# A change to a kernel

A Trainium2 kernel in Tile for eight cores. Each change is traced through the code before it is run; then its result is given, and at the end why.

## The inputs

From the reference program:

~~~python
D_MODEL = 1024
BATCH = 1
SEQ = 512
DEPTH = 2
GRID_W = 64
CTX_LEN = 256
ATTN_HEADS = 8
ATTN_KV_HEADS = 2
Q_PER_KV = ATTN_HEADS // ATTN_KV_HEADS
HEAD_DIM = 64
ATTN_WIDTH = ATTN_HEADS * HEAD_DIM
KV_WIDTH = ATTN_KV_HEADS * HEAD_DIM
Q_BLOCK = 128
ROPE_THETA = 10000.0
ATTN_SCALE = HEAD_DIM ** -0.5
SSD_INNER = D_MODEL // 2
SSD_HEAD_DIM = 64
SSD_HEADS = SSD_INNER // SSD_HEAD_DIM
SSD_GROUPS = 2
SSD_STATE = 128
SSD_CONV = 5
SSD_CHUNK = 128
SSD_CONV_CH = SSD_INNER + 2 * SSD_GROUPS * SSD_STATE
CM_CH = D_MODEL // 2
CM_KERNEL = 31
N_BRANCH = 3
EPS = 1e-6
IN_SPLITS = (ATTN_WIDTH, KV_WIDTH, KV_WIDTH, ATTN_WIDTH,
             SSD_CONV_CH, 2 * SSD_HEADS, SSD_INNER,
             2 * CM_CH, CM_CH,
             N_BRANCH * D_MODEL)
IN_COLS = (2 * ATTN_WIDTH + 2 * KV_WIDTH + SSD_CONV_CH + 2 * SSD_HEADS + SSD_INNER
           + 3 * CM_CH + N_BRANCH * D_MODEL)
kernel_name = "hybrid_gated_attn_ssd_conformer_block"
~~~

The reference program's inputs, by name, type and shape, before any split over the cores:

~~~text
x: bfloat16 [1, 512, 1024]
c: bfloat16 [1, 1024]
ctx: bfloat16 [1, 256, 1024]
c_ctx: bfloat16 [1024]
w_mod: bfloat16 [2, 1024, 3072]
b_mod: bfloat16 [2, 3072]
norm_w: bfloat16 [2, 1024]
w_in: bfloat16 [2, 1024, 7440]
q_norm_w: bfloat16 [2, 64]
k_norm_w: bfloat16 [2, 64]
ssd_conv_w: bfloat16 [2, 5, 1024]
ssd_conv_b: bfloat16 [2, 1024]
ssd_A_log: bfloat16 [2, 2, 8]
ssd_dt_bias: bfloat16 [2, 2, 8]
ssd_D: bfloat16 [2, 8]
ssd_norm_w: bfloat16 [2, 512]
cm_conv_w: bfloat16 [2, 31, 512]
cm_conv_b: bfloat16 [2, 512]
cm_ln_w: bfloat16 [2, 512]
cm_ln_b: bfloat16 [2, 512]
w_br_attn: bfloat16 [2, 512, 1024]
w_br_ssd: bfloat16 [2, 512, 1024]
w_br_conv: bfloat16 [2, 512, 1024]
b_gate: bfloat16 [2, 3, 1024]
w_out: bfloat16 [2, 1024, 1024]
final_norm_w: bfloat16 [1024]
~~~

## The kernel

This version passes the check below. Parts that the changes do not touch are left out, as marked.

~~~python
import numpy as np
import ml_dtypes
import concourse.bass as bass
from concourse import mybir
F32 = mybir.dt.float32
F16 = mybir.dt.float16
BF = mybir.dt.bfloat16
AF = mybir.ActivationFunctionType
OP = mybir.AluOpType
AX = mybir.AxisListType
GROUPS = [list(range(8))]
EPS = 1e-6
CORE = ("core_a", "core_b", "hbm")
NBC, NQA, NXS, NGD = 0, 96, 224, 352
ECOLS = 418
LCOLS = 128
GC = 384
NWG = 3
R_NORM, R_MOD, R_C, R_CT = 0, 8, 11, 19
NROWA = 27
R_CN, R_CX, R_CM = 0, 3, 6
R_BN, R_BX, R_BM, R_QK = 22, 23, 24, 25
R_LW, R_LB, R_SW, R_BG = 26, 30, 34, 38
NROW = 62
def input_shard_spec():
    return {
        "w_mod": (None, None, CORE),
        "b_mod": (None, CORE),
        "cm_conv_w": (None, None, CORE),
        "cm_conv_b": (None, CORE),
        "ssd_A_log": (None, None, CORE),
        "ssd_dt_bias": (None, None, CORE),
        "ssd_D": (None, CORE),
    }
def _tables():
# ... lines 36 to 61 left out
    b16 = np.concatenate(
        [np.eye(128), np.full((128, 128), 1.0 / 512), id2, np.tile((up - 1.0) * 1e30, (1, 4)), np.tile((lo - 1.0) * 1e30, (1, 4))], axis=1
# ... lines 64 to 66 left out
def kernel(tc, ins, outs):
    nc = tc.nc
    V, A, T, G = nc.vector, nc.scalar, nc.tensor, nc.gpsimd
# ... lines 70 to 76 left out
    with ExitStack() as es:
# ... lines 78 to 80 left out
        P = es.enter_context(tc.sbuf_pool(name="const", bufs=1))
        Wk = es.enter_context(tc.sbuf_pool(name="work", bufs=1))
        PS = es.enter_context(tc.psum_pool(name="ps", bufs=1))
        def sb(shape, dt, name, bufs=1, tag=None):
            return Wk.tile(shape, dt, name=name, tag=tag or name, bufs=bufs)
        turn = [0, 0, 0]
        def bank(b, dt=F32, n=1, name="ps"):
            turn[2] += 1
            return PS.tile([128, n * (512 if dt == F32 else 1024)], dt, name=f"{name}_{turn[2]}", bufs=1, offset=2048 * b)
        def psb(dt=F32, name="pb"):
            turn[0] += 1
            return bank(2 * (turn[0] % 2), dt, 2, name)
        def psb2(name="pb"):
            turn[0] += 1
            return [bank(2 * (turn[0] % 2) + h, F32, 1, name) for h in range(2)]
        def psf(h=None, name="pf"):
            return bank(4, F32, 2, name) if h is None else bank(4 + h, F32, 1, name)
        def pss(dt=F32, cols=512, name="psm"):
            turn[1] += 1
            return bank(6 + turn[1] % 2, dt, 1, name)
        dma = nc.sync.dma_start
        stga = [P.tile([NROWA, 128], BF, name=f"stga{l}") for l in range(2)]
        stage2 = P.tile([NROW, 2, 128], BF, name="stage2")
        V.memset(stage2[:].rearrange("p l c -> p (l c)"), 0.0)
        stage = [stage2[:, l, :] for l in range(2)]
        c16 = P.tile([128, 768], F16, name="c16")
        cb16 = P.tile([128, 1344], BF, name="cb16")
        c32 = P.tile([128, 1538], F32, name="c32")
        def stage_head(l, dma):
            s = stga[l]
            if l == 0:
                dma(out=s[R_C : R_C + 8, :], in_=ins["c"][0].rearrange("(a b) -> a b", b=128))
                dma(out=s[R_CT : R_CT + 8, :], in_=ins["c_ctx"][:].rearrange("(a b) -> a b", b=128))
        def stage_mod(l, dma):
            s = stga[l]
            dma(out=s[R_MOD : R_MOD + 3, :], in_=ins["b_mod"][l].rearrange("(a b) -> a b", b=128))
            dma(out=s[R_NORM : R_NORM + 8, :], in_=ins["norm_w"][l].rearrange("(a b) -> a b", b=128))
# ... lines 118 to 120 left out
            def dma(out, in_):
                loads.append(dict(out=out, in_=in_))
            def taps(r, n, w, cols, src):
                o = s[r : r + n, :, :].rearrange("j l (t c) -> j l t c", t=2)
                i = src[:, 0 : 2 * n, :].rearrange("l (j t) c -> j l t c", t=2)
                for l in range(2):
                    dma(o[:, l, :, cols], i[:, l])
                dma(s[r + n : r + n + 1, :, cols], src[:, 2 * n : 2 * n + 1, :].rearrange("l j c -> j l c"))
            def vec(r, cols, src):
                dma(s[r : r + 1, :, cols], src.unsqueeze(0))
            def rows(r, n, src):
                dma(s[r : r + n, :, :], src.rearrange("l (a b) -> a l b", b=128))
# ... lines 133 to 151 left out
        scal = P.tile([128, 12], BF, name="scal")
        def load_scal(dma):
            dma(out=scal[:, 0:4], in_=ins["ssd_A_log"].rearrange("l a b -> (l a b)").partition_broadcast(128))
            dma(out=scal[:, 4:8], in_=ins["ssd_dt_bias"].rearrange("l a b -> (l a b)").partition_broadcast(128))
            dma(out=scal[:, 8:10], in_=ins["ssd_D"].rearrange("l b -> (l b)").partition_broadcast(128))
        wmod, winE, winL, wbr, wout = {}, {}, {}, {}, {}
        xin = P.tile([128, 6, 1024], BF, name="xin", tag="wbr")
        xob = P.tile([96, 1024], BF, name="xob", tag="xob")
        def gate_load(t, src):
            V.tensor_copy(t, src)
        def load_wmod(l):
            wmod[l] = P.tile([128, 8, 384], BF, name=f"wmod{l}", tag="wmod")
            dma(out=wmod[l][:], in_=ins["w_mod"][l].rearrange("(k p) c -> p k c", p=128))
        def wpiece(t, l, dst, off, n):
            dma(out=t[:, :, dst : dst + n], in_=ins["w_in"][l][:, bass.ds(off, n)].rearrange("(k p) c -> p k c", p=128))
        p64, g64, g128 = pid * 64, grp * 64, grp * 128
        def load_winE(l, after=None):
            t = winE[l] = P.tile([128, 8, ECOLS], BF, name=f"winE{l}", tag="winE")
            if after is not None:
                gate_load(t[:, 0, 0:1], after)
            wpiece(t, l, NBC, pid * 32 + 1792, 32)
            wpiece(t, l, NBC + 32, pid * 32 + 2048, 32)
            wpiece(t, l, NBC + 64, pid * 32 + (pid // 2) * 64 - grp * 192 + 512, 32)
        def load_winE2(l, after=None):
            t = winE[l]
            if after is not None:
                gate_load(t[0:32, 0, NXS : NXS + 1], after)
            wpiece(t, l, NXS, p64 + 1280, 64)
            wpiece(t, l, NXS + 64, p64 + 2320, 64)
            wpiece(t, l, NQA, p64, 64)
            wpiece(t, l, NQA + 64, p64 + 768, 64)
            wpiece(t, l, NGD, p64 + 3856, 64)
            wpiece(t, l, NGD + 64, pid + 2304, 1)
            wpiece(t, l, NGD + 65, pid + 2312, 1)
        def load_winL(l, after=None):
            t = winL[l] = P.tile([128, 8, LCOLS], BF, name=f"winL{l}", tag="winL")
            if after is not None:
                gate_load(t[:, 0, 0:1], after)
            wpiece(t, l, 0, p64 + 2832, 64)
            wpiece(t, l, 64, p64 + 3344, 64)
        def load_wg(l, i, after=None):
            t = P.tile([128, 8, GC], BF, name="wg", tag="wg", bufs=NWG)
            if after is not None:
                gate_load(t[0:32, 0, 0:1], after)
            j = 3 * i
            while j < 3 * i + 3:
                m = min(3 * i + 3 - j, 8 - j % 8)
                c = 4368 + 1024 * (2, 1, 0)[j // 8] + 128 * (j % 8)
                o = 128 * (j - 3 * i)
                dma(out=t[:, :, o : o + 128 * m], in_=ins["w_in"][l][:, c : c + 128 * m].rearrange("(k p) c -> p k c", p=128))
                j += m
            return t
        def load_wbr(l, branches):
            if l not in wbr:
                wbr[l] = P.tile([128, 3, 4, 1024], BF, name=f"wbr{l}", tag="wbr")
            for b in branches:
                nm = ("w_br_attn", "w_br_ssd", "w_br_conv")[b]
                dma(out=wbr[l][:, b, :, :], in_=ins[nm][l].rearrange("(k p) c -> p k c", p=128))
        def load_wout(l, hs=(0, 1), after=None):
            if l not in wout:
                wout[l] = P.tile([128, 8, 1024], BF, name=f"wout{l}", tag="wout")
            for h in hs:
                if after is not None:
                    gate_load(wout[l][0:32, 4 * h, 0:1], after)
                dma(out=wout[l][:, 4 * h : 4 * h + 4, :], in_=ins["w_out"][l][512 * h : 512 * h + 512, :].rearrange("(k p) c -> p k c", p=128))
# ... lines 217 to 225 left out
        def load_x(t):
            if t < 4:
                dma(out=xin[:, t, :], in_=ins["x"][0][t * 128 : (t + 1) * 128, :])
            else:
                dma(out=xin[:, t, :], in_=ins["ctx"][0][(t - 4) * 128 : (t - 3) * 128, :])
# ... lines 231 to 245 left out
        def const(v, name):
            t = P.tile([128, 1], F32, name=name)
            V.memset(t[:], v)
            return t
# ... lines 250 to 253 left out
        o1024 = P.tile([128, 1], BF, name="o1024")
        V.memset(o1024[:], 1.0 / 1024)
        def rsqrt(out, src, shape, mul, eps, tmp):
            V.tensor_scalar(tmp, src, mul, eps, OP.mult, OP.add)
            G.tensor_tensor(out, tmp, nhalf[0 : shape[0], :].to_broadcast(shape), OP.pow)
        bufN = P.tile([128, 392], F16, name="bufN")
        raw = P.tile([128, 768], F16, name="raw")
        bufX = P.tile([128, 392], F16, name="bufX")
        bufM = P.tile([128, 416], F16, name="bufM")
        for t in (bufN, bufX, bufM):
            V.memset(t[:], 0.0)
        qT = P.tile([65, 768], F16, name="qT")
        kT = P.tile([65, 768], F16, name="kT")
        V.memset(kT[64:65, :], 1.0)
        vrow = P.tile([128, 6, 128], F16, name="vrow")
        V.memset(vrow[:], 1.0)
        def prep_a(l, d):
            pp = pss(BF, 1024, name="paps")
            nr = NROWA if l == 0 else R_C
            T.transpose(pp[:, 0:nr], stga[l][0:nr, :], idb[0:nr, 0:nr])
            d["pa"] = P.tile([128, NROWA], F32, name=f"pa{l}")
            V.tensor_copy(d["pa"][:, 0:nr], pp[:, 0:nr])
        def prep(l, d):
            pp = pss(BF, 1024, name="pvps")
            T.transpose(pp[:, 0:NROW], stage[l], idb[0:NROW, 0:NROW])
            V.tensor_copy(d["pv"][:], pp[:, 0:NROW])
        def prep2(l, d):
            pv = d["pv"]
            wqk = P.tile([128, 1], F32, name="wqk", tag="wqk", bufs=2)
            V.tensor_scalar(wqk[0:64, :], pv[0:64, R_QK : R_QK + 1], 0.125, None, OP.mult)
            V.tensor_copy(wqk[64:128, :], pv[64:128, R_QK : R_QK + 1])
            pw = P.tile([128, 128], F16, name="pw", tag="pw", bufs=1)
            V.tensor_scalar(pw[:], perm16, wqk[:], None, OP.mult)
            an = an4[:, 2 * l : 2 * l + 2]
            hbg = P.tile([128, 24], F32, name="hbg", tag="hbg", bufs=2)
            V.tensor_scalar(hbg[:], pv[:, R_BG : R_BG + 24], 0.5, None, OP.mult)
            dtb = P.tile([128, 2], F32, name="dtb", tag="dtb", bufs=2)
            V.tensor_copy(dtb[:], scal[:, 4 + 2 * l : 6 + 2 * l])
            dsk = P.tile([128, 1], F32, name="dsk", tag="dsk", bufs=2)
            V.tensor_scalar(dsk[:], scal[:, 8 + l : 9 + l], 2.0**-6, None, OP.mult)
            pv2 = P.tile([128, 25], F32, name="pv2", tag="pv2", bufs=2)
# ... lines 295 to 297 left out
            dN = P.tile([128, 3, 128], BF, name="dN", tag="dN")
            dX = P.tile([128, 3, 128], BF, name="dX", tag="dX")
            dM = P.tile([128, 16, 128], BF, name="dM", tag="dM")
            def diag(eng, t, r, k):
                for p_, w_ in ((0, pv), (1, pv2)):
                    eng.tensor_tensor(
                        t[:, :, 64 * p_ : 64 * p_ + 64], id2.unsqueeze(1).to_broadcast([128, k, 64]),
                        w_[:, r : r + k].unsqueeze(2).to_broadcast([128, k, 64]), OP.mult,
                    )
# ... lines 307 to 309 left out
            sw = P.tile([64, 2, 4], F32, name="sw", tag="sw", bufs=2)
            V.tensor_copy(sw[0:64, 0, :], pv[0:64, R_SW : R_SW + 4])
            V.tensor_copy(sw[0:64, 1, :], pv[64:128, R_SW : R_SW + 4])
            d.update(pv2=pv2, sw=sw, dN=dN, dX=dX, dM=dM, pw=pw, an=an, hbg=hbg, dtb=dtb, dsk=dsk, wqk=wqk)
        sc = P.tile([128, 8, 4], F16, name="sc")
        def mod_mm(l, d, mp, copy):
            for k in range(8):
                T.matmul(mp[0:4, 0:384], lhsT=sc[:, k, :], rhs=wmod[l][:, k, :], start=(k == 0), stop=(k == 7))
            d["ms"] = sb([4, 384], F32, "ms", tag="rq")
            copy(d["ms"][:], mp[0:4, 0:384])
        def mod_send(l, d, mt, mall, cc, sem):
# ... lines 321 to 323 left out
            ml = P.tile([128, 3, 2], F32, name=f"ml{l}")
# ... lines 325 to 335 left out
        def mod_post(l, d):
            mv = d["mall"][:].rearrange("p r (a b) -> p (r a) b", b=2)
            Am = P.tile([128, 2, 8], F32, name=f"Am{l}")
            Sh = P.tile([128, 2, 8], F32, name=f"Sh{l}")
            nw = d["pa"][:, R_NORM : R_NORM + 8]
            for w in range(2):
                V.scalar_tensor_tensor(Am[:, w, :], mv[:, 8:16, w], 1.0, nw, OP.add, OP.mult)
                V.tensor_copy(Sh[:, w, :], mv[:, 0:8, w])
            d.update(Am=Am, Sh=Sh)
        def gate_cols(d):
            mv = d["mall"][:].rearrange("p r (a b) -> p (r a) b", b=2)
            g2 = sb([128, 8, 96], F16, "g2", tag="gB")
            V.tensor_scalar(g2[:, :, 0:64], mv[:, 16:24, 0].unsqueeze(2).to_broadcast([128, 8, 64]), 0.5, None, OP.mult)
            d["g2"] = g2
        def gate_rows(d):
            gp = psf(0, "gp")
            for k in range(8):
                T.matmul(gp[64 * (k // 4) : 64 * (k // 4) + 64, 128 * (k % 4) : 128 * (k % 4) + 128], lhsT=d["g2"][:, k, 0:64], rhs=id16, start=True, stop=True)
            gb = P.tile([128, 512], F32, name="gb", tag="wmod")
            A.activation(gb[:], gp[:, 0:512], AF.Copy)
            d["gb"] = gb
        D0, D1 = ({"pv": P.tile([128, NROW], F32, name=f"pv{l}")} for l in range(2))
        prep_a(0, D0)
        pv0 = D0["pa"]
        A.preload_act_table_set("natural_log_exp_and_others")
        th = sb([128, 16], F32, "th")
        A.activation(th[:], pv0[:, R_C : R_C + 16], AF.Exp, scale=-1.0)
        V.tensor_scalar(th[:], th[:], 1.0, None, OP.add)
        V.reciprocal(th[:], th[:])
        V.tensor_tensor(th[:], th[:], pv0[:, R_C : R_C + 16], OP.mult)
        scv = sc[:].rearrange("p k (h w) -> p h w k", h=2)
        thv = th[:].rearrange("p (w k) -> p w k", w=2)
        V.tensor_copy(scv[:, 0], thv)
        V.tensor_tensor(scv[:, 1], thv, scv[:, 0], OP.subtract)
        mall0, mall1 = (P.tile([128, 8, 6], F32, name=f"mall{l}") for l in range(2))
        hT = [P.tile([128, 4, 768], F16, name=f"hT{h}", tag=f"hT{h}") for h in range(2)]
        ss = sb([128, 6], F32, "ss")
        rs = sb([128, 6], F32, "rs")
        xn = P.tile([128, 6, 1024], F16, name="xn", tag="xn")
        xps = [bank(b, F16, 1, "xtp") for b in (2, 3, 0, 1)]
        def square(t):
            sqj = sb([128, 1024], BF, "sqj", tag="f3", bufs=2)
            if t % 2:
                V.scalar_tensor_tensor(sqj[:], xin[:, t, :], 1.0, xin[:, t, :], OP.mult, OP.mult, accum_out=ss[:, t : t + 1])
            else:
                A.activation(sqj[:], xin[:, t, :], AF.Square, accum_out=ss[:, t : t + 1])
        def rstd(t):
            u = slice(t, t + 2)
            A.activation(rs[:, u], ss[:, u], AF.Ln, scale=1.0 / 1024, bias=epst[:])
            A.activation(rs[:, u], rs[:, u], AF.Exp, scale=-0.5)
        def normal(t):
            V.tensor_scalar(xn[:, t, :], xin[:, t, :], rs[:, t : t + 1], None, OP.mult)
        def xtrans(t):
            for k in range(8):
                if t < 4:
                    o = xps[k // 2][:, 512 * (k % 2) + 128 * t : 512 * (k % 2) + 128 * t + 128]
                else:
                    o = cps[k // 4][:, 256 * (k % 4) + 128 * (t - 4) : 256 * (k % 4) + 128 * (t - 3)]
                T.transpose(o, xn[:, t, 128 * k : 128 * k + 128], id16)
        square(0)
        square(1)
        rstd(0)
        normal(0)
        normal(1)
        square(2)
        square(3)
        square(5)
        with tc.collective(replica_groups=GROUPS, shared_outs=[mall0[:]], sems=1) as cc:
            mod_mm(0, D0, pss(name="modp"), lambda o, i: A.activation(o, i, AF.Copy))
            xtrans(0)
            mod_send(0, D0, pss(name="modt"), mall0, cc, cc.sems[0])
        load_winL(0, D0["ml"][:, 0, 0:1])
        for kw in rest[18:]:
            dma(**kw)
        load_winE2(0)
        xtrans(1)
        rstd(2)
        square(4)
        normal(2)
        normal(3)
        rstd(4)
        normal(4)
        A.activation(xn[:, 5, :], xin[:, 5, :], AF.Copy, scale=rs[:, 5:6])
        cps = [pss(F16, 1024, "ctp") for _ in range(2)]
        for t in range(2, 6):
            xtrans(t)
        mod_post(0, D0)
        Am, Sh_ = D0["Am"], D0["Sh"]
        def to_h(on_act, k, w):
            n_ = (512, 256)[w]
            src = (xps[k // 2], cps[k // 4])[w]
            i = src[:, n_ * (k % (2, 4)[w]) :][:, 0:n_]
            o = hT[k // 4][:, k % 4, 512 * w : 512 * w + n_]
            if on_act:
                A.activation(o, i, AF.Identity, bias=Sh_[:, w, k : k + 1], scale=Am[:, w, k : k + 1])
            else:
                V.tensor_scalar(o, i, Am[:, w, k : k + 1], Sh_[:, w, k : k + 1], OP.mult, OP.add)
        for k in range(8):
            to_h(k // 2 % 2, k, 0)
        for k in range(8):
            to_h(k // 4, k, 1)
        an4 = P.tile([128, 4], F32, name="an4")
        A.activation(an4[:], scal[:, 0:4], AF.Exp)
        V.tensor_scalar(an4[:], an4[:], -1.0, None, OP.mult)
        hO = P.tile([128, 8, 96], F16, name="hO", tag="hO")
        for h in range(2):
            G.tensor_copy(hO[:, 4 * h : 4 * h + 4, 0:64], hT[h][:, :, bass.ds(pid * 64, 64)])
            G.tensor_copy(hO[:, 4 * h : 4 * h + 4, 64:96], hT[h][:, :, bass.ds(pid * 32 + 512, 32)])
        def comm(l, n, extra):
            d1 = sb([128, 8, n], F16, "d1")
            d2 = sb([64, 8, n], F16, "d2")
            d3 = sb([64, 8, n], F16, "d3")
            rcv = P.tile([96, 8, 768], F16, name=f"rcv{l}", tag="xn")
            block = tc.collective(replica_groups=GROUPS, shared_outs=[rcv[:], d1[:], d2[:], d3[:]] + [t[:] for t in extra], sems=4 + len(extra))
            return d1, d2, d3, rcv, block, block.__enter__()
        def layer(l, d, hx, hc_, n, ho, midA, midB, midC, window):
            last = l == 1
            pv = d["pv"]
            nl = 512 if last else 768
            nch = 4 if last else 6
            def proj(W, c0, M, c=True, ps=None, ks=range(8)):
                ps = psb2(name="pj") if ps is None else ps
                for k in ks:
                    T.matmul(ps[0][0:M, 0:512], lhsT=W[:, k, c0 : c0 + M], rhs=hx(k), start=(k == 0), stop=(k == 7))
                    if c:
                        T.matmul(ps[1][0:M, 0:256], lhsT=W[:, k, c0 : c0 + M], rhs=hc_(k), start=(k == 0), stop=(k == 7))
                return ps
            def conv_steps(ps, dg, buf, steps, k, off):
                for i in steps:
                    j, o, c, w = (i, 0, 0, 256) if i < k else (i - k, off, 256, 128)
                    T.matmul(ps[:, c : c + w], lhsT=dg[:, j, :], rhs=buf[:, o + j : o + j + w], start=(j == 0), stop=(j == k - 1))
            def conv_silu(dg, buf, out, row):
                ps = pss(name="cv")
                conv_steps(ps, dg, buf, range(6), 3, 260)
                for p_, b_ in ((0, pv), (1, d["pv2"])):
                    hs = slice(64 * p_, 64 * p_ + 64)
                    A.activation(out[:, p_:768:2], ps[hs, 0:384], AF.Silu, bias=b_[hs, row : row + 1])
            def xc(ap512):
                return ap512.rearrange("p (s f) -> p s f", s=8)
            def pieces(ap):
                yield xc(ap[:, 0:512]), slice(0, 64)
                if not last:
                    yield xc(ap[:, 512:768]), slice(64, 96)
            E_, L_ = winE[l], winL[l]
            s1 = sb([128, 8, n], F16, "s1")
            s2 = sb([64, 8, n], F16, "s2")
            s3 = sb([64, 8, n], F16, "s3")
            d1, d2, d3, rcv, block, cc = d["comm"]
            def exchange(j, dst, src):
                inc = cc.remote_dma_broadcast_einops(dst[:], src[:], remote_sem=cc.sems[j], rearrange="R p S f -> S p R f")
                cc.wait_inc(cc.sems[j], inc, acquire=[dst[:]])
            gt = sb([128, 24, n], F16, "gt")
            wgt = d["wg"]
            def gates(slot):
                q = d["slots"].get(slot)
                if q is None:
                    return
                wt = wgt[q]
                gp = psf(q % 2, "gatep")
                for t in range(3):
                    for k in range(8):
                        T.matmul(gp[:, 128 * t : 128 * t + n], lhsT=wt[:, k, 128 * t : 128 * t + 128], rhs=ho[:, k, 0:n], start=(k == 0), stop=(k == 7))
                if q + NWG < 8 and slot not in ("a", "b"):
                    wgt.append(load_wg(l, q + NWG))
                V.scalar_tensor_tensor(
                    gt[:, 3 * q : 3 * q + 3, :],
                    gp[:, 0:384].rearrange("p (t f) -> p t f", f=128)[:, :, 0:n],
                    0.5,
                    d["hbg"][:, 3 * q : 3 * q + 3].unsqueeze(2).to_broadcast([128, 3, n]),
                    OP.mult,
                    OP.add,
                )
            def rstd_cols(sq_, w_, eps, name):
                mp = pss(name=name + "p")
                for r in range(8):
                    T.matmul(mp[0:n, 0:1], lhsT=sq_(r), rhs=w_, start=(r == 0), stop=(r == 7))
                rr = sb([96, 1], F32, name + "c")
                rsqrt(rr[0:n, :], mp[0:n, 0:1], [n, 1], 1.0, eps, rr[0:n, :])
                return rr
            def rstd_bcast(rr, name):
                rb = pss(name=name + "b")
                T.matmul(rb[:, 0:n], lhsT=rr[0:n, :].to_broadcast([n, 128]), rhs=id32[0:n, 0:n], start=True, stop=True)
                return rb
            def rstd_rows(sq_, w_, eps, name):
                return rstd_bcast(rstd_cols(sq_, w_, eps, name), name)
            for x_ in "abc":
                gates(x_)
            ps, psg = psb2(name="pj"), [psf(0, "pg"), psf(1, "pg")]
            if not last:
                for w, f, n_ in ((0, hx, 512), (1, hc_, 256)):
                    for ks in (range(4), range(4, 8)):
                        for W, c0, M, o in ((E_, NBC, 96, ps), (L_, 0, 128, psg)):
                            for k in ks:
                                T.matmul(o[w][0:M, 0:n_], lhsT=W[:, k, c0 : c0 + M], rhs=f(k), start=(k == 0), stop=(k == 7))
                    if w == 0:
                        prep(0, d)
                        prep2(0, d)
            for ks in (range(4), range(4, 8)) if last else ():
                proj(E_, NBC, 96, ps=ps, ks=ks)
                proj(L_, 0, 128, c=False, ps=psg, ks=ks)
            pa_, pb_ = ps
            snd = sb([96, 768], F16, "snd")
            A.activation(bufN[0:64, 1:257], pa_[0:64, 0:512:2], AF.Copy)
            V.tensor_copy(bufN[64:128, 261:389], pb_[0:64, 1:256:2])
            A.activation(bufN[0:64, 261:389], pb_[0:64, 0:256:2], AF.Copy)
            V.tensor_copy(bufN[64:128, 1:257], pa_[0:64, 1:512:2])
            V.tensor_copy(snd[64:96, 0:512], pa_[64:96, 0:512])
            V.tensor_copy(snd[64:96, 512:768], pb_[64:96, 0:256])
            A.preload_act_table_set("silu_and_others")
            tg = sb([64, 768], F16, "tg")
            segs = ((0, 512, 0),) if last else ((0, 512, 0), (512, 256, 272))
            for b, (c0, w, o) in enumerate(segs):
                A.activation(tg[:, c0 : c0 + w], psg[b][64:128, 0:w], AF.Tanh, scale=0.5)
                for h in range(2):
                    e = o + 8 - h
                    V.scalar_tensor_tensor(
                        bufM[64 * h : 64 * h + 64, e : e + w // 2], tg[:, c0 + 1 - h : c0 + w : 2], 1.0, psg[b][0:64, 1 - h : w : 2], OP.add, OP.mult
                    )
            conv_silu(d["dN"], bufN, snd[0:64, :], R_BN)
            inc = cc.remote_dma_broadcast_einops(rcv[:], snd[:], remote_sem=cc.sems[2], repeat="R p f -> S p R f")
            cc.wait_inc(cc.sems[2], inc, acquire=[rcv[:]])
            d["loads"](snd[0:32, 0:1])
            ps = proj(E_, NXS, 128)
            zs = sb([64, 768], F16, "zs")
            if not last:
                A.activation(zs[:, 512:768], ps[1][64:128, 0:256], AF.Silu)
            for h in range(2):
                V.tensor_copy(bufX[64 * h : 64 * h + 64, 1:257], ps[0][0:64, h:512:2])
            A.activation(zs[:, 0:512], ps[0][64:128, 0:512], AF.Silu)
            for h in range(2):
                V.tensor_copy(bufX[64 * h : 64 * h + 64, 261:389], ps[1][0:64, h:256:2])
            ps = proj(E_, NQA, 128, c=not last)
            gas = sb([64, 768], F16, "gas")
            if not last:
                A.activation(gas[:, 512:768], ps[1][64:128, 0:256], AF.Silu)
            V.tensor_copy(raw[0:64, 0:512], ps[0][0:64, 0:512])
            A.activation(gas[:, 0:512], ps[0][64:128, 0:512], AF.Silu)
            if not last:
                V.tensor_copy(raw[0:64, 512:768], ps[1][0:64, 0:256])
            xsT = sb([64, 768], F16, "xsT")
            conv_silu(d["dX"], bufX, xsT, R_BX)
            ps = proj(E_, NGD, 66)
            def piece(c0, j, w=768):
                return rcv[c0 : c0 + 32, bass.ds(grp * 4 + j, 1), 0:w].rearrange("p a f -> p (a f)")
            BT = sb([128, 768], F16, "BT")
            CT = sb([128, 768], F16, "CT")
            vT = sb([64, 768], F16, "vT")
            for j in range(2):
                V.tensor_copy(raw[64 + 32 * j : 96 + 32 * j, :], piece(64, j))
            for j in range(4):
                V.tensor_copy(BT[32 * j : 32 * j + 32, :], piece(0, j))
            for j in range(4):
                G.tensor_copy(CT[32 * j : 32 * j + 32, 0:nl], piece(32, j, nl))
            for j in range(2):
                G.tensor_copy(vT[32 * j : 32 * j + 32, :], piece(64, 2 + j))
            dtT = sb([66, 768], F32, "dtT")
            sq = sb([128, 768], F16, "sq", tag="E", bufs=2)
            A.activation(sq[:], raw[:], AF.Square, scale=1.0 / 16)
            A.preload_act_table_set("natural_log_exp_and_others")
            A.activation(dtT[64:66, 0:512], ps[0][64:66, 0:512], AF.Copy)
            if not last:
                V.tensor_copy(s1[64:128, :, 64:96], xc(ps[1][0:64, 0:256]))
            A.activation(dtT[64:66, 512:768], ps[1][64:66, 0:256], AF.Copy)
            V.tensor_copy(s1[64:128, :, 0:64], xc(ps[0][0:64, 0:512]))
            cvm = psf(0, "cvm")
            nst = 16 if last else 32
            conv_steps(cvm, d["dM"], bufM, range(0, 6), 16, 272)
            dp = pss(name="dtp")
            for c in range(6):
                T.transpose(dp[:, 2 * c : 2 * c + 2], dtT[64:66, 128 * c : 128 * c + 128], id32[64:66, 64:66])
            conv_steps(cvm, d["dM"], bufM, range(6, nst), 16, 272)
            dx = sb([128, 6, 2], F32, "dx")
            V.tensor_tensor(dx[:], dp[:, 0:12].rearrange("p (c d) -> p c d", d=2), d["dtb"][:].unsqueeze(1).to_broadcast([128, 6, 2]), OP.add)
            de = sb([128, 6, 2], F32, "de")
            V.scalar_tensor_tensor(de[:], dx[:], -1.0, dx[:], OP.mult, OP.min)
            A.activation(de[:], de[:], AF.Exp)
            A.activation(de[:], de[:], AF.Ln, bias=one1[:])
            t1 = sb([128, 512], F32, "t1", bufs=2, tag="f3")
            t2 = sb([128, 512], F32, "t2", bufs=2, tag="f3")
            wqk = d["wqk"][:]
            V.scalar_tensor_tensor(t1[:], raw[:, 0:512], wqk, cos, OP.mult, OP.mult)
            dt = sb([128, 6, 2], F32, "dt")
            V.scalar_tensor_tensor(dt[:], dx[:], 0.0, de[:], OP.max, OP.add)
            a = sb([128, 6, 2], F32, "a")
            V.tensor_tensor(a[:], dt[:], d["an"].unsqueeze(1).to_broadcast([128, 6, 2]), OP.mult)
            ap2 = sb([128, 2, 6, 2], F16, "ap2")
            V.tensor_copy(ap2[:, 0], a[:])
            V.tensor_tensor(ap2[:, 1], a[:], ap2[:, 0], OP.subtract)
            midA()
            mp = psb(name="qkms")
            T.matmul(mp[:, 0:512], lhsT=blk, rhs=sq[:, 0:512], start=True, stop=True)
            T.matmul(mp[:, 512:768], lhsT=blk, rhs=sq[:, 512:768], start=True, stop=True)
            pp = pss(name="perm")
            T.matmul(pp[:, 0:512], lhsT=d["pw"][:], rhs=raw[:, 0:512], start=True, stop=True)
            rq = sb([128, 768], F32, "rq")
            A.activation(rq[:], mp[:, 0:768], AF.Ln, bias=epst[:])
            A.activation(rq[:], rq[:], AF.Exp, scale=-0.5)
            cp = pss(name="cum")
            for r in range(2):
                T.matmul(cp[:, 6 * r : 6 * r + 6], lhsT=tri[r], rhs=a[:, :, r], start=True, stop=True)
            T.matmul(cp[:, 12:24], lhsT=one32, rhs=a[:].rearrange("p c d -> p (c d)"), start=True, stop=True)
            for p_, b_ in ((0, pv), (1, d["pv2"])):
                hs = slice(64 * p_, 64 * p_ + 64)
                for c0, c1, e0, e1 in ((0, 256, 0, 64), (256, 384, 64, 96))[: 1 if last else 2]:
                    V.tensor_scalar(
                        s1[0:64, :, e0 + p_ : e1 : 2], cvm[hs, c0:c1].rearrange("p (s f) -> p s f", s=8), 0.5, b_[hs, R_BM : R_BM + 1], OP.mult, OP.add
                    )
            exchange(0, d1, s1)
            if last:
                d["loads2"](s1[0:32, 0, 63:64])
            ncum = sb([128, 2, 6], F32, "ncum")
            V.tensor_scalar(ncum[:].rearrange("p a b -> p (a b)"), cp[:, 0:12], -1.0, None, OP.mult)
            tot = sb([128, 6, 2], F32, "tot")
            V.tensor_copy(tot[:].rearrange("p a b -> p (a b)"), cp[:, 12:24])
            wd = sb([128, 6, 2], F32, "wd")
            V.tensor_tensor(wd[:], tot[:], ncum[:].rearrange("p d c -> p c d"), OP.add)
            eA, Em, aps = [], [], []
            for r in range(2):
                ap = psb(name="abc")
                for c in range(nch):
                    for p in range(2):
                        T.matmul(
                            ap[:, 128 * c : 128 * c + 128], lhsT=ap2[:, p, c, r : r + 1].to_broadcast([128, 128]), rhs=trih[r],
                            start=(c % 4 == 0 and p == 0), stop=False, skip_group_check=True,
                        )
                e_ = sb([128, 768], F16, "eA", bufs=2)
                A.activation(e_[:, 0:nl], ap[:, 0:nl], AF.Exp)
                eA.append(e_)
                aps.append(ap)
            A.activation(wd[:], wd[:], AF.Exp, bias=ln6[:])
            et = sb([128, 6, 2], F32, "et")
            A.activation(et[:], tot[:], AF.Exp)
            V.tensor_tensor(t2[:], pp[:, 0:512], sin, OP.mult)
            V.tensor_tensor(t1[:], t1[:], t2[:], OP.add)
            V.tensor_tensor(qT[0:64, 0:512], t1[0:64, :], rq[0:64, 0:512], OP.mult)
            V.tensor_tensor(kT[0:64, 0:512], t1[64:128, :], rq[64:128, 0:512], OP.mult)
            if not last:
                V.scalar_tensor_tensor(qT[0:64, 512:768], raw[0:64, 512:768], wqk[0:64, :], rq[0:64, 512:768], OP.mult, OP.mult)
            V.scalar_tensor_tensor(kT[0:64, 512:768], raw[64:128, 512:768], wqk[64:128, :], rq[64:128, 512:768], OP.mult, OP.mult)
            V.tensor_tensor(wd[:], wd[:], dt[:], OP.mult)
            for r in range(2):
                ap = aps[r]
                T.matmul(ap[:, 0:512], lhsT=idb, rhs=mk[r], start=False, stop=True, skip_group_check=True)
                if not last:
                    T.matmul(ap[:, 512:768], lhsT=idb, rhs=mk[r][:, 0:256], start=False, stop=True, skip_group_check=True)
                m = sb([128, 768], F16, f"m{r}")
                for c in range(nch):
                    A.activation(m[:, 128 * c : 128 * c + 128], ap[:, 128 * c : 128 * c + 128], AF.Exp, bias=ncum[:, r, c : c + 1])
                Em.append(m)
            nm = sb([128, 6], F32, "nm")
            def smax(t):
                sp = psb(name="sp")
                T.matmul(sp[:, 0:512], lhsT=qT[0:64, 128 * t : 128 * t + 128], rhs=kT[0:64, 0:512], start=True, stop=True)
                T.matmul(sp[:, 512:768], lhsT=qT[0:64, 128 * t : 128 * t + 128], rhs=kT[0:64, 512:768], start=True, stop=True)
                V.tensor_reduce(nm[:, t : t + 1], sp[:, 0:768], AX.X, OP.max, negate=True)
            gates(0)
            smax(0)
            gates(1)
            smax(1)
            smax(2)
            midB()
            bp = pss(F16, 1024, name="bp")
            for c in range(6):
                T.transpose(bp[:, 128 * c : 128 * c + 128], BT[:, 128 * c : 128 * c + 128], id16)
            Br = sb([128, 768], F16, "Br")
            A.activation(Br[:], bp[:, 0:768], AF.Copy)
            xp = pss(F16, 1024, name="xp")
            for c in range(6):
                T.transpose(xp[:, 64 * c : 64 * c + 64], xsT[:, 128 * c : 128 * c + 128], id16[0:64, 0:64])
            xrow = sb([128, 6, 64], F16, "xrow")
            xpv = xrow[:]
            A.activation(xrow[:].rearrange("p c f -> p (c f)"), xp[:, 0:384], AF.Copy)
            smax(3)
            if not last:
                sp = pss(name="spc")
                for t in range(2):
                    T.matmul(sp[:, 256 * t : 256 * t + 256], lhsT=qT[0:64, 512 + 128 * t : 640 + 128 * t], rhs=kT[0:64, 512:768], start=True, stop=True)
                V.tensor_reduce(nm[:, 4:6], sp[:, 0:512].rearrange("p (a b) -> p a b", b=256), AX.X, OP.max, negate=True)
            cbp = psb(name="cbp")
            for c in range(nch):
                T.matmul(cbp[:, 128 * c : 128 * c + 128], lhsT=BT[:, 128 * c : 128 * c + 128], rhs=CT[:, 128 * c : 128 * c + 128], start=True, stop=True)
            cb = sb([128, 768], F16, "cb", tag="E", bufs=2)
            A.activation(cb[:, 0:nl], cbp[:, 0:nl], AF.Copy, scale=2.0**-6)
            np_ = psb(name="nmp")
            for t in range(nch):
                T.transpose(np_[0:1, 128 * t : 128 * t + 128], nm[:, t : t + 1], id32)
            A.activation(qT[64:65, 0:nl], np_[0:1, 0:nl], AF.Copy)
            xd = sb([128, 2, 6, 64], F16, "xd")
            xw = sb([128, 6, 2, 64], F16, "xw")
            for r in range(2):
                V.tensor_tensor(xw[:, :, r, :], xpv, wd[:, :, r].unsqueeze(2).to_broadcast([128, 6, 64]), OP.mult)
                G.tensor_tensor(xd[:, r, 0:nch, :], xpv[:, 0:nch, :], dt[:, 0:nch, r].unsqueeze(2).to_broadcast([128, nch, 64]), OP.mult)
            midC(cc)
            PT = P.tile([128, 6, 768], F16, name="PT", tag="xn")
            def scores(s):
                w = 768 if (s >= 4 and not last) else 512
                sp = psb(name="st")
                T.matmul(sp[:, 0:512], lhsT=kT[0:65, 128 * s : 128 * s + 128], rhs=qT[0:65, 0:512], start=True, stop=True)
                if w == 768:
                    T.matmul(sp[:, 512:768], lhsT=kT[0:65, 128 * s : 128 * s + 128], rhs=qT[0:65, 512:768], start=True, stop=True)
                A.activation(PT[:, s, 0:w], sp[:, 0:w], AF.Exp)
            scores(0)
            dp = psf(name="dst") if last else psb(name="dst")
            for c in range(6):
                T.matmul(dp[:, 128 * c : 128 * c + 128], lhsT=Br[:, 128 * c : 128 * c + 128], rhs=xw[:, c, :, :].rearrange("p d f -> p (d f)"), start=True, stop=True)
            S = sb([128, 6, 2, 64], F32, "S", bufs=2, tag="f3")
            dsv = dp[:, 0:768].rearrange("p (c d f) -> p c d f", d=2, f=64)
            V.memset(S[:, 4, 0, :], 0.0)
            V.memset(S[:, 5, 1, :], 0.0)
            fo, bo = (4, 5, 0, 1, 2, 3), (5, 4, 3, 2, 1, 0)
            for i in range(5):
                for r, o in ((0, fo), (1, bo)):
                    u, v = o[i], o[i + 1]
                    V.scalar_tensor_tensor(S[:, v, r, :], S[:, u, r, :], et[:, u, r : r + 1], dsv[:, u, r, :], OP.mult, OP.add)
            Sh = sb([128, 6, 2, 64], F16, "Sh")
            G.tensor_copy(Sh[:], S[:])
            vc = d1[0:64]
            mp = pss(name="mean")
            for r in range(8):
                T.matmul(mp[:, 0:n], lhsT=o512h[0:64, :], rhs=vc[:, r, :], start=(r == 0), stop=(r == 7))
            dc = sb([64, 8, n], F16, "dc")
            V.tensor_tensor(dc[:], vc, mp[0:64, 0:n].unsqueeze(1).to_broadcast([64, 8, n]), OP.subtract)
            sqc = sb([64, 8, n], BF, "sqc")
            G.tensor_tensor(sqc[:], dc[:], dc[:], OP.mult)
            for r in range(2):
                V.tensor_tensor(Em[r][:, 0:nl], Em[r][:, 0:nl], cb[:, 0:nl], OP.mult)
                G.tensor_tensor(eA[r][:, 0:nl], CT[:, 0:nl], eA[r][:, 0:nl], OP.mult)
            gsh = sb([128, 4, n], F16, "gsh")
            d1v = d1[:].rearrange("p (a b) f -> p a b f", b=2)
            for h in range(2):
                G.tensor_copy(gsh[64 * h : 64 * h + 64], d1v[64:128, :, h, :])
            gates(2)
            scores(1)
            vp = pss(F16, 1024, name="vp")
            for c in range(6):
                T.transpose(vp[:, 64 * c : 64 * c + 64], vT[:, 128 * c : 128 * c + 128], id16[0:64, 0:64])
            V.tensor_copy(vrow[:, :, 0:64], vp[:, 0:384].rearrange("p (c f) -> p c f", f=64))
            scores(2)
            gates(3)
            scores(3)
            gates(4)
            if not last:
                window()
            scores(4)
            gates(5)
            scores(5)
            yp = psb(name="yp")
            for c in range(nch):
                cs = slice(128 * c, 128 * c + 128)
                terms = [(xd[:, 0, c, :], Em[0][:, cs]), (xd[:, 1, c, :], Em[1][:, cs])]
                if c != 4:
                    terms.append((Sh[:, c, 0, :], eA[0][:, cs]))
                if c != 5:
                    terms.append((Sh[:, c, 1, :], eA[1][:, cs]))
                for i, (x_, m_) in enumerate(terms):
                    T.matmul(yp[0:64, cs], lhsT=x_, rhs=m_, start=(i == 0), stop=(i == len(terms) - 1))
            yt = sb([64, 768], F16, "yt")
            V.scalar_tensor_tensor(yt[:, 0:nl], xsT[:, 0:nl], d["dsk"][0:64, :], yp[0:64, 0:nl], OP.mult, OP.add)
            for (v, sl), (z, _) in zip(pieces(yt[:]), pieces(zs[:])):
                V.tensor_tensor(s3[:, :, sl], v, z, OP.mult)
            exchange(3, d3, s3)
            if not last:
                gate_load(wbr[0][0:32, 0, 0, 0:1], s3[0:32, 0, 0:1])
                load_wbr(0, (0,))
            rlc = rstd_cols(lambda r: sqc[:, r, :], o512[0:64, 0:1], EPS, "rl")
            op = psb2(name="op")
            if not last:
                for s in (4, 5):
                    T.matmul(op[1][:, 0:256], lhsT=vrow[:, s, :], rhs=PT[:, s, 512:768], start=(s == 4), stop=(s == 5))
            for s in range(6):
                T.matmul(op[0][:, 0:512], lhsT=vrow[:, s, :], rhs=PT[:, s, 0:512], start=(s == 0), stop=(s == 5))
            rl = rstd_bcast(rlc, "rl")
            rc = sb([64, 768], F32, "rc", bufs=2, tag="f3")
            og = sb([64, 768], F32, "og", bufs=2, tag="f3")
            if not last:
                V.tensor_tensor(og[:, 512:768], op[1][0:64, 0:256], gas[:, 512:768], OP.mult)
                A.activation(rc[:, 512:768], op[1][64:128, 0:256], AF.Ln)
            A.activation(rc[:, 0:512], op[0][64:128, 0:512], AF.Ln)
            rls = sb([64, n], F32, "rls")
            V.tensor_copy(rls[:], rl[0:64, 0:n])
            dcv = dc[:].rearrange("p (a b) f -> p a b f", b=2)
            dn = sb([128, 4, n], F16, "dn")
            for h in range(2):
                G.tensor_tensor(dn[64 * h : 64 * h + 64], dcv[:, :, h, :], rls[:].unsqueeze(1).to_broadcast([64, 4, n]), OP.mult)
            V.tensor_tensor(og[:, 0:512], op[0][0:64, 0:512], gas[:, 0:512], OP.mult)
            A.activation(rc[:, 0:nl], rc[:, 0:nl], AF.Exp, scale=-1.0)
            for (v, sl), (z, _) in zip(pieces(og[:]), pieces(rc[:])):
                V.tensor_tensor(s2[:, :, sl], v, z, OP.mult)
            exchange(1, d2, s2)
            block.__exit__(None, None, None)
            if last:
                load_wout(1, (1,), s2[0:32, 0, 0:1])
            if not last:
                load_wout(0, (0, 1), s2[0:32, 0, 0:1])
                D1["wg"] = [load_wg(1, 0, s2[0:32, 0, 0:1])]
            d3v = d3[:].rearrange("p (a b) f -> p a b f", b=2)
            un = sb([128, 4, n], F16, "un")
            sqs = sb([128, 8, n], BF, "sqs", tag="sqc")
            V.tensor_tensor(sqs[0:64], d3[:], d3[:], OP.mult)
            for h, e_ in ((0, V), (1, G)):
                w_ = d["sw"][:, h, :].unsqueeze(2).to_broadcast([64, 4, n])
                e_.tensor_tensor(un[64 * h : 64 * h + 64], d3v[:, :, h, :], w_, OP.mult)
            gates(6)
            gates(7)
            gates("d")
            if not last:
                D1["wg"].append(load_wg(1, 1, s2[0:32, 0, 0:1]))
                load_winE(1)
                load_winL(1)
            A.preload_act_table_set("silu_and_others")
            rc2 = rstd_cols(lambda r: sqs[0:64, r, :], o512[0:64, 0:1], EPS * 2.0**-12, "rl2")
            uc = sb([128, 4, n], F16, "uc")
            for k in range(4):
                A.activation(uc[:, k, :], dn[:, k, :], AF.Silu, bias=pv[:, R_LB + k : R_LB + k + 1], scale=pv[:, R_LW + k : R_LW + k + 1])
            A.activation(gsh[:], gsh[:], AF.Silu)
            A.activation(gt[:, 8:16, :], gt[:, 8:16, :], AF.Tanh)
            A.activation(gt[:, 0:8, :], gt[:, 0:8, :], AF.Tanh)
            def branch(wt, u, alloc, name, ts_=range(8)):
                ps = alloc(name=name)
                for t in ts_:
                    o = 128 * (t - ts_[0])
                    for k in range(4):
                        T.matmul(ps[:, o : o + n], lhsT=wt(k)[:, 128 * t : 128 * t + 128], rhs=u[:, k, :], start=(k == 0), stop=(k == 3))
                return ps[:, 0 : 128 * len(ts_)].rearrange("p (t f) -> p t f", f=128)[:, :, 0:n]
            yT = sb([128, 8, n], F16, "yT")
            yc = sb([128, 8, n], F16, "yc", tag="tg")
            ts = sb([128, 8, n], F16, "ts", tag="snd")
            halves = (range(0, 4), range(4, 8))
            d2v = d2[:].rearrange("p (a b) f -> p a b f", b=2)
# ... lines 865 to 867 left out
            A.activation(gt[:, 16:24, :], gt[:, 16:24, :], AF.Tanh)
            A.preload_act_table_set("natural_log_exp_and_others")
            if not last:
                mod_post(1, D1)
            V.tensor_tensor(uc[:], uc[:], gsh[:], OP.mult)
# ... lines 873 to 890 left out
        def loads0(src):
            gate_load(c32[0:32, 2:3], src)
            dma(out=c32[:, 2:], in_=d_f32[:, 2:])
            dma(out=cb16[:, 320:], in_=d_b16[:, 320:])
            stage_mod(1, dma)
            D0["wg"] += [load_wg(0, i, src) for i in range(0, NWG)]
            dma(out=xob[0:64, :], in_=ins["x"][0][bass.ds(pid * 64, 64), :])
            dma(out=xob[64:96, :], in_=ins["ctx"][0][bass.ds(pid * 32, 32), :])
            load_wmod(1)
            load_wbr(0, (2, 1))
# ... lines 901 to 903 left out
        def midB0():
            mod_mm(1, D1, psf(0, "modp"), lambda o, i: A.activation(o, i, AF.Copy))
        def midC0(cc):
            mod_send(1, D1, psf(1, "modt"), mall1, cc, cc.sems[4])
        xT0 = P.tile([128, 8, 96], BF, name="xT0")
        def window0():
            xp0 = pss(BF, 1024, name="xobp")
            for k in range(8):
                T.transpose(xp0[:, 96 * k : 96 * k + 96], xob[:, 128 * k : 128 * k + 128], idb[0:96, 0:96])
            V.tensor_copy(xT0[:].rearrange("p k f -> p (k f)"), xp0[:, 0:768])
# ... lines 914 to 928 left out
        xt1 = P.tile([128, 8, 96], F32, name="xt1")
# ... lines 930 to 944 left out
        A.activation(rxh[:], rx[:], AF.Exp, scale=-0.5)
        A.preload_act_table_set("silu_and_others")
        hs = P.tile([128, 8, 96], F16, name="hs", tag="hO")
        for q in range(2):
# ... lines 949 to 951 left out
        hA = [P.tile([128, 8, 384], F16, name=f"hA{h}", tag=f"hT{h}") for h in range(2)]
# ... lines 953 to 964 left out
        def loads1(src):
            wgt1 = D1["wg"]
            for i in (3, 4):
                wgt1.append(load_wg(1, i, src))
            wbr[1] = P.tile([128, 3, 4, 1024], BF, name="wbr1", tag="wbr")
            gate_load(wbr[1][0:32, 1, 0, 0:1], src)
            load_wbr(1, (1,))
        def loads1b(src):
            gate_load(wbr[1][0:32, 2, 0, 0:1], src)
            load_wbr(1, (2,))
# ... lines 975 to 977 left out
        def midC1(cc):
            xr = psf(1, "xr")
            for k in range(8):
                T.transpose(xr[64 * (k // 4) : 64 * (k // 4) + 64, 128 * (k % 4) : 128 * (k % 4) + 128], xt1[:, k, 0:64], id32)
            x12 = P.tile([128, 2, 512], F32, name="x12", tag="winE")
            D1["x12"] = x12
            load_wbr(1, (0,))
            load_wout(1, (0,))
            A.activation(x12[:, 0, :], xr[:], AF.Copy)
# ... lines 987 to 990 left out
        fnw = P.tile([128, 512], BF, name="fnw", tag="xob")
# ... lines 992 to 1016 left out
        yo = [P.tile([128, 256], BF, name=f"yo{j}") for j in range(2)]
        yall = [P.tile([128, 8, 256], BF, name=f"yall{j}", tag=f"hT{j}") for j in range(2)]
# ... lines 1019 to 1028 left out
~~~

## The check

Each version is built for the chip and then run in the instruction-level simulator with its race detector on. The run must end, and the outputs must be finite and agree with the reference within bounds. A version can fail by a data race, a semaphore race, a deadlock, NaN or inf, wrong values, a read of memory that it has not written, or a refusal by the build. The simulator fills memory that was never written with NaN and refuses most reads of bytes that still belong to an earlier tile. Tile gives a tile its slot at its first write; tiles of one tag take their slots in the order in which the code first writes them, while other ready work may be reordered; a deadlock over slots is found when the kernel is built. The race detector takes semaphore waits and drains, with what follows from them, as order. Queue order serves between TensorE's matmuls and transposes, except in the row-tile case below; on another engine it does not order a compute instruction's write after an earlier compute instruction's read, whatever the distance. It also counts as data races, when nothing orders them, two engines on one PSUM bank and 32-partition quadrant, reads included; two matmuls from different row tiles of one tiling mode into one bank and quadrant; and two Pool instructions in which different Q7 cores both read or both write the same 16 partitions, the cores being counted from each operand's start partition. A wait on an engine's compute instruction covers its earlier compute instructions. Most reads of SBUF or PSUM bytes last written under another tensor's name are refused, padding included.

## Change 1, to the kernel above

~~~diff
--- before.py
+++ after.py
@@ -535,13 +535,13 @@
                 proj(L_, 0, 128, c=False, ps=psg, ks=ks)
             pa_, pb_ = ps
             snd = sb([96, 768], F16, "snd")
+            A.preload_act_table_set("silu_and_others")
             A.activation(bufN[0:64, 1:257], pa_[0:64, 0:512:2], AF.Copy)
             V.tensor_copy(bufN[64:128, 261:389], pb_[0:64, 1:256:2])
             A.activation(bufN[0:64, 261:389], pb_[0:64, 0:256:2], AF.Copy)
             V.tensor_copy(bufN[64:128, 1:257], pa_[0:64, 1:512:2])
             V.tensor_copy(snd[64:96, 0:512], pa_[64:96, 0:512])
             V.tensor_copy(snd[64:96, 512:768], pb_[64:96, 0:256])
-            A.preload_act_table_set("silu_and_others")
             tg = sb([64, 768], F16, "tg")
             segs = ((0, 512, 0),) if last else ((0, 512, 0), (512, 256, 272))
             for b, (c0, w, o) in enumerate(segs):
@@ -665,13 +665,13 @@
             A.activation(wd[:], wd[:], AF.Exp, bias=ln6[:])
             et = sb([128, 6, 2], F32, "et")
             A.activation(et[:], tot[:], AF.Exp)
+            if not last:
+                G.scalar_tensor_tensor(qT[0:64, 512:768], raw[0:64, 512:768], wqk[0:64, :], rq[0:64, 512:768], OP.mult, OP.mult)
+            G.scalar_tensor_tensor(kT[0:64, 512:768], raw[64:128, 512:768], wqk[64:128, :], rq[64:128, 512:768], OP.mult, OP.mult)
             V.tensor_tensor(t2[:], pp[:, 0:512], sin, OP.mult)
             V.tensor_tensor(t1[:], t1[:], t2[:], OP.add)
             V.tensor_tensor(qT[0:64, 0:512], t1[0:64, :], rq[0:64, 0:512], OP.mult)
             V.tensor_tensor(kT[0:64, 0:512], t1[64:128, :], rq[64:128, 0:512], OP.mult)
-            if not last:
-                V.scalar_tensor_tensor(qT[0:64, 512:768], raw[0:64, 512:768], wqk[0:64, :], rq[0:64, 512:768], OP.mult, OP.mult)
-            V.scalar_tensor_tensor(kT[0:64, 512:768], raw[64:128, 512:768], wqk[64:128, :], rq[64:128, 512:768], OP.mult, OP.mult)
             V.tensor_tensor(wd[:], wd[:], dt[:], OP.mult)
             for r in range(2):
                 ap = aps[r]
~~~

### Trace

1. The diff, hunk by hunk.
- Hunk 1: `A.preload_act_table_set("silu_and_others")` moves from after the two `snd[64:96]` copies to before `A.activation(bufN[0:64, 1:257], ...)`. No buffer, bank, tag or index changes.
- Hunk 2: the `qT[0:64, 512:768]` product (layer 0 only) and the `kT[0:64, 512:768]` product move from V to G and sit before the `t2` multiply. They touch `raw`, `wqk`, `rq`, `qT`, `kT`, with [64, 256] streams and [64, 1] scalars.

2. Hunk 1: does an activation between the two places need the old table? The two ScalarE instructions passed over are the `bufN` writes with `AF.Copy`. The Trainium skill's ScalarE page lists copy among the cheap functions carried by every set, so both hold under the silu set. The next functions are `AF.Tanh` on `tg` and `AF.Silu` in `conv_silu`, as before. Were an activation to meet the wrong set, that page also says a compiler pass puts a load before each activation that needs one. This is a timing matter.

3. Hunk 2, operand memories. Is any operand in PSUM, which GpSimd cannot reach? `raw` and `qT`, `kT`, `wqk` come from `P.tile`, and `rq = sb([128, 768], F32, "rq")` from `Wk`; all are SBUF. The PSUM operand `mp` was consumed by `A.activation(rq[:], mp[:, 0:768], AF.Ln, ...)`, and `pp` stays with V in the `t2` line. No PSUM operand crosses to G.

4. Shapes and partitions. First product: output, both streams and scalar start at partition 0, 64 partitions, 256 columns. Second: output starts at 0, inputs `raw[64:128]`, `wqk[64:128]`, `rq[64:128]` at 64. A GpSimd shift of partitions also occurs in `G.tensor_copy(gsh[64 * h : ...], d1v[64:128, :, h, :])`. Dtypes are F16 `raw`, F32 scalar, F32 `rq`, F16 out.

5. Is `scalar_tensor_tensor` with a pointer scalar legal on G? Printed G instructions are `tensor_copy` and `tensor_tensor`. The Trainium skill does not say whether the Pool engine takes the fused form; it neither lists it as barred nor shows it. Two multiplies over SBUF streams break no stated operand rule. This stays an open risk of a build refusal.

6. Are the inputs complete before G reads? `raw[0:64, 512:768]` is written by V from `ps[1]` in layer 0, `raw[64:128, :]` by V from `piece(64, j)`. `rq` is written by the two activations above, and the final Exp writes it in place. All writers precede G in the code, and Tile makes cross-engine semaphores for each tracked access. `wqk` is written whole in `prep2`, in its printed lines, by V.

7. Are readers of the results held? `smax(t)` multiplies `kT[0:64, 512:768]`; in layer 0 the `spc` matmuls read `qT[0:64, 512:...]`. Both follow the G writes in the code, so TensorE waits on G for those columns and on V for columns 0:512. `scores` reads row 64 too; `kT[64]` is the memset of ones, `qT[64:65]` comes from A. Neither overlaps the G outputs.

8. Write after read, layer 1. G rewrites `kT[0:64, 512:768]` after layer 0's `scores` matmuls on TensorE: a cross-engine edge. V rewrites `raw` after G's layer 0 read: this edge was once within V, and is now V waiting on G. Both are tracked through the named tiles. In layer 1 `qT[0:64, 512:768]` is not rewritten, and no reader exists: `smax` covers t 0 to 3, the `spc` block is skipped, `w` is 512.

9. Slot of tag "rq", one buffer. `midB0` calls `mod_mm(1, ...)`, whose `ms` shares the tag and is written by A. Does the new G reader form a cycle? G needs only `rq`, `raw`, `wqk` and older `kT`/`qT` readers, none of which depend on `ms`. Release of `rq` then frees A's `ms` write. Order is `rq` Exp, G and V reads, `ms`: no cycle.

10. Q7 cores. The two products read opposite halves of `raw`, `rq` and `wqk` and write different tiles. Between the two, both outputs start at partition 0, so the same cores write the same partitions. Layer 1's `kT` write counts cores from start partition 0, as layer 0's did, so the same cores write the same partitions.

11. Values. Argument order and `OP.mult, OP.mult` are unchanged, and columns 512:768 are independent of `t1`, `t2`. No number changes beyond rounding.

12. Weighing. No race, cycle or value fault is found. The riskiest new access is G's read of `rq`, against the later `ms` in its slot, closed by `tag="rq"` coming after the reads and by release over all accessors. The remaining doubt is whether the builder accepts the fused instruction on G. The forecast is a pass, with a build refusal as the main alternative.

Verdict before the run: it passes the check (chance of passing: 66 in 100).

### Result

The version was refused by the build.

~~~text
ValueError: I-694: Engine Pool is invalid for TensorScalarPtr instruction. Must be DVE. A scalar_tensor_tensor runs only on the Vector engine (DVE), and the compiler refuses the program. Use nc.vector.scalar_tensor_tensor
~~~

## Trying a fix

Step 5 names this risk. I-694 refuses Pool for `TensorScalarPtr`, the form behind both `G.scalar_tensor_tensor` lines writing `qT[0:64, 512:768]` and `kT[0:64, 512:768]`. Each needs a Pool form the kernel already uses: two `G.tensor_tensor` products, with `wqk` broadcast.

~~~diff
--- before.py
+++ after.py
@@ -667,6 +667,8 @@
             A.activation(et[:], tot[:], AF.Exp)
             if not last:
-                G.scalar_tensor_tensor(qT[0:64, 512:768], raw[0:64, 512:768], wqk[0:64, :], rq[0:64, 512:768], OP.mult, OP.mult)
-            G.scalar_tensor_tensor(kT[0:64, 512:768], raw[64:128, 512:768], wqk[64:128, :], rq[64:128, 512:768], OP.mult, OP.mult)
+                G.tensor_tensor(rq[0:64, 512:768], rq[0:64, 512:768], wqk[0:64, :].to_broadcast([64, 256]), OP.mult)
+                G.tensor_tensor(qT[0:64, 512:768], raw[0:64, 512:768], rq[0:64, 512:768], OP.mult)
+            G.tensor_tensor(rq[64:128, 512:768], rq[64:128, 512:768], wqk[64:128, :].to_broadcast([64, 256]), OP.mult)
+            G.tensor_tensor(kT[0:64, 512:768], raw[64:128, 512:768], rq[64:128, 512:768], OP.mult)
             V.tensor_tensor(t2[:], pp[:, 0:512], sin, OP.mult)
             V.tensor_tensor(t1[:], t1[:], t2[:], OP.add)
~~~

`G.tensor_tensor` with F16 and F32 inputs and a broadcast column already builds for `xd`. Scaling `rq` in place needs no space and keeps fp32; V reads only its columns 0:512. Both inputs of each product start on the same partition, and the halves stay separate, so cores 0 to 3 both write and read `rq[64:128]`. The new risk is the Pool read after the Pool write, which Tile tracks. A pass is likely. Chance of passing: 88 in 100.

The patched version was refused by the build.

~~~text
(Matmult: I-1956)Source Kernel "test_kernel:timed_kernel"File "kernel.py",line 983 [INTERNAL_ERROR] [NCC_IBIR151] PSUM partition on transpose matrix multiplication outputs must be 0, got partition 64 instead! - Please open a support ticket at https:/issues/new. You may also be able to obtain more information using the 'XLA_IR_DEBUG' and 'XLA_HLO_DEBUG' environment variables.
~~~

### A second try, on top of the first

The run no longer shows I-694: the four `G.tensor_tensor` products drew no refusal, and another error now shows. NCC_IBIR151 says a transpose output must start at PSUM partition 0 and got 64, at line 983. The first patch adds two lines, so 983 is the `T.transpose` in `midC1`, line 981 of the kernel. Its output starts at 64 * (k // 4): 0 for k 0 to 3, 64 for k 4 to 7. Neither the change nor the patch touches that line, and the message does not explain why the kernel above passed with it. A repair can fill the same rows without transpose mode. `gate_rows` does so with a matmul against an identity, at the same offsets. Every other printed transpose writes from partition 0.

~~~diff
--- before.py
+++ after.py
@@ -981,5 +981,5 @@
             xr = psf(1, "xr")
             for k in range(8):
-                T.transpose(xr[64 * (k // 4) : 64 * (k // 4) + 64, 128 * (k % 4) : 128 * (k % 4) + 128], xt1[:, k, 0:64], id32)
+                T.matmul(xr[64 * (k // 4) : 64 * (k // 4) + 64, 128 * (k % 4) : 128 * (k % 4) + 128], lhsT=xt1[:, k, 0:64], rhs=id32, start=True, stop=True)
             x12 = P.tile([128, 2, 512], F32, name="x12", tag="winE")
             D1["x12"] = x12
~~~

A plain matmul computes `lhsT.T @ rhs`, so with `id32` it gives the transposed [64, 128] block in the same place, and the transpose rule no longer applies. Each block has its own rows and columns and nothing accumulates later, so repeated starts are harmless. The risks are fp32 rounding, a rule on fp32 output at partition 64, and a further refusal in left-out lines. The Pool products have also not yet been simulated. Chance of passing: 76 in 100.

The patched version passed the check.

The last run confirms that the build takes the Pool products and the `midC1` matmul together, and that the simulator finds no fault; the patched version was not run on a chip. The patch cures the fault and keeps both products on Pool. It gives up the fused form, scales `rq` in place, and drops transpose mode in `midC1`. The first repair was run without the second and was refused at `midC1`; no run had hunk 1 alone or the second repair alone. The printed lines show no other place to mend.

## Why change 1 failed

The first rule comes from the build's own message: a `scalar_tensor_tensor` runs only on the Vector engine. Before the change both products were `V.scalar_tensor_tensor`, and that engine protected them.

The second refusal's message states a separate rule: the output of a transpose must start at PSUM partition 0. The kernel above passed with the same `T.transpose` line in `midC1`, so nothing printed settles why the refusal appeared only after the first patch, or in which cases the build applies the rule. A plain matmul against an identity is not held to it, as `gate_rows` and the last run show.

On a chip. The build refuses this version, so no program exists and nothing reaches a chip.

The trace in hindsight. Step 5 went wrong. It asked the deciding question, "Is `scalar_tensor_tensor` with a pointer scalar legal on G?", and then let "Two multiplies over SBUF streams break no stated operand rule" carry it, though it kept the doubt open. An operation fit for V need not exist on G. The printed code was a hint, not a proof: every `scalar_tensor_tensor` in it is called on `V`, while the printed compute instructions on `G` are `tensor_copy` and `tensor_tensor`, also where work is shared out as in `for h, e_ in ((0, V), (1, G))`. Step 12 named a build refusal as the main alternative but ranked it below a pass. The second refusal fell on a line outside the diff, which the trace had no cause to examine. The patched version has neither refused form.

To carry over. When an instruction is moved from the Vector engine to Pool, check that Pool has that very instruction before tracing its operands: a `scalar_tensor_tensor` is refused there, while `tensor_tensor` with a broadcast column passed.
